# A change to a kernel

A Trainium2 kernel in Tile. Each change is traced through the code before it is run; then its result is given, and at the end why.

## The inputs

From the reference program:

~~~python
D_MODEL = 2048
BATCH = 1
SEQ = 128
DEPTH = 2
DEC_BATCH = 1
DEC_SEQ = 128
PAST_LEN = 128
GRID_W = 64
H_RET = 8
DK_RET = 128
DV_RET = 128
D_RET = H_RET * DV_RET
H_ATT = 8
H_KV = 2
G_ATT = H_ATT // H_KV
DH_ATT = 128
D_ATT = H_ATT * DH_ATT
D_MIX = D_RET + D_ATT
D_IN = 2 * H_RET * DK_RET + 2 * H_RET * DV_RET + H_ATT * DH_ATT + 2 * H_KV * DH_ATT
WINDOW = 128
BLOCK = 128
D_FF = 5632
CONV_W = 3
N_MOD = 6
ROPE_BASE = 10000.0
EPS = 1e-6
NEG_INF = -1e30
kernel_name = "hybrid_retention_swa_prefix_dit_step"
_drawn_inputs = setup_inputs
def setup_inputs(seed: int = 0) -> dict:
    key = jax.random.key(seed)
    ks = jax.random.split(key, 20)
    f32 = jnp.float32
    nrm = lambda k, shape, s: jax.random.normal(k, shape, f32) * s
    base_decay = jnp.log1p(-(2.0 ** (-5.0 - jnp.arange(H_RET, dtype=f32))))
    return {
        "x_prompt": nrm(ks[0], (BATCH, SEQ, D_MODEL), 1.0),
        "x_sample": nrm(ks[1], (DEC_BATCH, DEC_SEQ, D_MODEL), 1.0),
        "cache_k": nrm(ks[2], (DEC_BATCH, DEPTH, H_KV, PAST_LEN, DH_ATT), 1.0),
        "cache_v": nrm(ks[3], (DEC_BATCH, DEPTH, H_KV, PAST_LEN, DH_ATT), 1.0),
        "state_ret": nrm(ks[4], (DEC_BATCH, DEPTH, 2, H_RET, DK_RET, DV_RET), 0.1),
        "c": nrm(ks[5], (DEC_BATCH, D_MODEL), 1.0),
        "c_ctx": nrm(ks[6], (D_MODEL,), 1.0),
        "w_mod": nrm(ks[7], (DEPTH, D_MODEL, N_MOD * D_MODEL), 0.5 * D_MODEL ** -0.5),
        "b_mod": nrm(ks[8], (DEPTH, N_MOD * D_MODEL), 0.02),
        "w_in": nrm(ks[9], (DEPTH, D_MODEL, D_IN), D_MODEL ** -0.5),
        "w_out": nrm(ks[10], (DEPTH, D_MIX, D_MODEL), D_MIX ** -0.5),
        "ret_log_decay": base_decay * (1.0 + nrm(ks[11], (DEPTH, 2, H_RET), 0.05)),
        "ret_gn": 1.0 + nrm(ks[12], (DEPTH, D_RET), 0.02),
        "att_sink": nrm(ks[13], (DEPTH, H_ATT), 0.5),
        "w_up": nrm(ks[14], (DEPTH, D_MODEL, 2 * D_FF), D_MODEL ** -0.5),
        "conv_w": nrm(ks[15], (DEPTH, CONV_W, 2 * D_FF), CONV_W ** -0.5),
        "conv_b": nrm(ks[16], (DEPTH, 2 * D_FF), 0.02),
        "w_down": nrm(ks[17], (DEPTH, D_FF, D_MODEL), D_FF ** -0.5),
        "final_gain": 1.0 + nrm(ks[18], (D_MODEL,), 0.02),
    }
def setup_inputs(seed=0):
    import zlib
    import numpy as np
    out = dict(_drawn_inputs(seed))
    spreads = {}
    factors = {'cache_k': 2.903,
     'state_ret': 2.98,
     'ret_gn': 8.0,
     'att_sink': 8.0,
     'conv_b': 7.386,
     'final_gain': 2.843}
    for name, (base, spread) in spreads.items():
        noise = np.random.default_rng([zlib.crc32(name.encode()), seed]).standard_normal(out[name].shape)
        drawn = base * np.exp(spread * noise) if base else spread * noise
        out[name] = __import__('jax').numpy.asarray(drawn.astype(out[name].dtype))
    for name, factor in factors.items():
        out[name] = (out[name] * factor).astype(out[name].dtype)
    return out
~~~

## The kernel

This version passes the check below.

~~~python
from collections import deque
from contextlib import ExitStack
import concourse.bass as bass
import concourse.tile as tile
from concourse import mybir
from concourse._compat import with_exitstack
F32 = mybir.dt.float32
F32R = mybir.dt.float32r
BF16 = mybir.dt.bfloat16
AF = mybir.ActivationFunctionType
ALU = mybir.AluOpType
AX = mybir.AxisListType
P = 128
D = 2048
KC = D // P
DEPTH = 2
NH = 8
FF = 5632
FC = FF // P
EPS = 1e-6
SCALE = 128 ** -0.5
PIECE = 8
UNIT = 8
MUNIT = 16
LOOK = 3
RAWB = 5
MODB = 3
THIRDS = ((0, 16), (16, 16), (32, 12))
_C = {}
_n = 0
for _name, _w in (("ident", 128), ("bmod", DEPTH * 96), ("perm", 128), ("cos", 128), ("sin", 128), ("diff", 128),
                  ("idx", 4), ("convw", DEPTH * 3 * 2 * FC),
                  ("convb", DEPTH * 2 * FC), ("gn", DEPTH * NH), ("gain", KC), ("sink", DEPTH * NH),
                  ("lgd", DEPTH * 2 * NH)):
    _C[_name] = (_n, _w)
    _n += _w
NCST = _n
WIDE = 8
WNAME = {"kv": "w_in", "q": "w_in", "ret": "w_in", "out": "w_out", "up": "w_up", "down": "w_down"}
def build_work():
    groups, items = [], []
    def add(kind, l, ns, kcs, **kw):
        groups.append(dict(kind=kind, l=l, ns=ns, kcs=kcs, key=f"{WNAME[kind]}{l}", parts=1, **kw))
        return len(groups) - 1
    def item(gi, kcs, part=0, major=0):
        order = [(i, kc) for kc in kcs[:major] for i in range(4)]
        order += [(i, kc) for i in range(4) for kc in kcs[major:]]
        items.append(dict(g=gi, order=order, part=part))
    def duo(ga, gb):
        order = [(i, kc) for kc in full[:12] for i in range(8)]
        order += [(i + k, kc) for i in range(0, 8, 2) for k in range(2) for kc in full[12:]]
        items.append(dict(g=ga, gb=gb, order=order, part=0))
    full = list(range(KC))
    mix = list(range(8, 16)) + list(range(8))
    for l in range(DEPTH):
        heads = [add("kv", l, [40, 41, 42, 43], full)]
        heads += [add("q", l, [32 + 4 * g + i for i in range(4)], full, g=g) for g in range(2)]
        heads += [add("ret", l, [h, 8 + h, 16 + h, 24 + h], full, h=h) for h in range(NH)]
        if l == 0:
            for q in range(3):
                for gi in heads[:WIDE]:
                    groups[gi]["parts"] = 4
                    item(gi, full[4 * q:4 * q + 4], q)
            for i in (0, 1, 2, 8, 3, 4, 9, 5, 6, 7, 10):
                item(heads[i], full[12:] if i < WIDE else full, 3 if i < WIDE else 0)
        else:
            duo(heads[0], heads[1])
            for gi in heads[2:]:
                item(gi, full)
        for j in range(4):
            item(add("out", l, [4 * j + i for i in range(4)], mix), mix, major=12 if j == 0 else 0)
        for t, (c0, nc_) in enumerate(THIRDS):
            for c in range(c0, c0 + nc_, 2):
                gi = add("up", l, [c, FC + c, c + 1, FC + c + 1], full, c=c, c0=c0)
                if c == 2:
                    duo(gi - 1, gi)
                elif c > 2:
                    item(gi, full)
            kcs = list(range(nc_))
            for j in range(4):
                gi = add("down", l, [4 * j + i for i in range(4)], kcs, c0=c0, last=t == len(THIRDS) - 1)
                item(gi, kcs, major=nc_ - 4 if j == 0 else 0)
    pieces, units, length = [], [], {}
    for it in items:
        g = groups[it["g"]]
        key = g["key"]
        for a in range(0, len(it["order"]), PIECE):
            if not units or units[-1]["key"] != key or units[-1]["n"] == UNIT:
                if units:
                    pieces[-1]["lastp"] = True
                units.append(dict(key=key, n=0, off=length.get(key, 0), tiles=[]))
            u = units[-1]
            tiles = it["order"][a:a + PIECE]
            pieces.append(dict(u=len(units) - 1, a=u["n"], it=it, first=a == 0, tiles=tiles, lastp=False))
            base = g.get("c0", 0) if g["kind"] == "down" else 0
            ns = g["ns"] + (groups[it["gb"]]["ns"] if "gb" in it else [])
            u["tiles"] += [(base + kc, ns[n]) for n, kc in tiles]
            u["n"] += PIECE
            length[key] = length.get(key, 0) + PIECE
    pieces[-1]["lastp"] = True
    return groups, items, pieces, units, length
MU = KC * KC // MUNIT
PESEQ = [(0, 2), (0, 3)]
QSTART = [(0, 1 - i // 2, b) for b in range(4) for i in (0, 2)]
QMID = [(1, 2, 1), (1, 2, 2), (1, 2, 3)]
QNORM = {("up", 0): (0, 5, 0), ("kv", 1): (1, 2, 0), ("up", 1): (1, 5, 0)}
QSEQ = QSTART + QMID + list(QNORM.values())
DVESEQ = [(l, v, u) for l, v, n in ((0, 4, 0), (0, 5, 4), (1, 1, 0), (1, 0, 0), (1, 4, 0), (1, 3, 0), (1, 5, 4))
          for u in range(n, KC)]
DSHARE = {"kv": 0.38, "q": 0.38, "ret": 0.38, "out": 0.42, "up": 0.36, "down": 0.42}
@with_exitstack
def body(ctx: ExitStack, tc: tile.TileContext, io):
    nc = tc.nc
    groups, items, pieces, units, _ = build_work()
    events = []
    mods = [("mod", (l, v, u)) for l, v in PESEQ for u in range(MU)]
    mods += [("modq", (*q, h)) for q in QMID for h in range(MU // 4)]
    dots = [(*d, k) for d in DVESEQ for k in range(2)]
    issued = [0, 0]
    gstart = {}
    for j, p in enumerate(pieces):
        g = groups[p["it"]["g"]]
        gstart.setdefault((g["kind"], g["l"]), j)
        g.setdefault("first", j)
    def mod_event():
        if issued[0] < len(mods):
            events.append(mods[issued[0]])
            issued[0] += 1
    def dot_event():
        if issued[1] < len(dots):
            l, v, u, k = dots[issued[1]]
            events.append(("dot", (l, v, u, k)))
            if (u, k) == (KC - 1, 1):
                events.append(("dend", (l, v)))
            issued[1] += 1
    ahead = 3 * 2 * WIDE
    knots = [(ahead - 5, 0), (gstart["out", 0], 3 * MU // 2), (gstart["up", 0] - 6, 2 * MU), (gstart["kv", 1] + 16, 2 * MU),
             (gstart["out", 1] - 2, 11 * MU // 4)]
    def quota(j, knots):
        if j <= knots[0][0]:
            return 0
        for (a, x), (b, y) in zip(knots, knots[1:]):
            if j <= b:
                return x + (y - x) * (j - a) // (b - a)
        return knots[-1][1]
    first_use = {0: "kv", 1: "kv", 2: "out", 3: "up", 4: "up", 5: "down"}
    due = [gstart[first_use[v], l] - 6 for l, v, u, k in dots]
    room = [0.0] * len(pieces)
    for j, p in enumerate(pieces):
        g = groups[p["it"]["g"]]
        ends = any(gstart[k] - 6 < j <= gstart[k] + 12 for k in QNORM)
        if not ends:
            if j >= gstart["out", 0]:
                room[j] = DSHARE[g["kind"]]
            elif j >= ahead or j >= 2 * WIDE and j % (2 * WIDE) >= 11:
                room[j] = 0.3
    plan, credit, nd = [0] * len(pieces), 0.0, 0
    for j in range(len(pieces)):
        while nd < len(dots) and due[nd] <= j:
            plan[j], nd = plan[j] + 1, nd + 1
        rate = max([sum(x <= d for x in due[nd:]) / max(sum(room[j:d]), 0.1) for d in sorted(set(due[nd:]))], default=0)
        credit = min(credit + room[j] * rate, 2.0)
        if room[j] and nd < len(dots) and (nd % 2 or credit >= 1):
            plan[j], credit, nd = 1, credit - 1, nd + 1
        if j + 1 < len(pieces) and room[j] and not room[j + 1] and nd % 2:
            plan[j], nd = plan[j] + 1, nd + 1
    def startup(b, i):
        for h in range(MU // 8):
            events.append(("modq", (0, 1 - i // 2, b, MU // 8 * (i % 2) + h)))
    for i in range(4):
        startup(0, i)
        if i == 1:
            events.append(("norm1", None))
        if i == 2:
            events.append(("norm2", None))
    events.append(("hu", (0, 0, range(0, 4))))
    events.append(("fin", None))
    events.append(("presplit", 1))
    events.append(("h", (0, 0, range(0, 4))))
    events.append(("presplit", LOOK))
    events.append(("tables", 0))
    nq = 2 * WIDE
    for j, p in enumerate(pieces):
        g = groups[p["it"]["g"]]
        kind, l = g["kind"], g["l"]
        if "gb" in p["it"] and p["first"]:
            w = 0 if kind == "kv" else 1
            start = j
            q = QNORM[kind, l]
            events.append(("modq", (*q, 1)))
            events.append(("norm1", None))
            for h in range(2, 4):
                events.append(("modq", (*q, h)))
            events.append(("norm2", None))
            for k in range(2):
                events.append(("h", (l, w, range(k, k + 1))))
            chunks = deque(range(2, KC))
        for (k, n), q in QNORM.items():
            if j == gstart[k, n] - 4:
                events.append(("modq", (*q, 0)))
        hs = []
        if "gb" in p["it"]:
            if (j - start) % 3 != 2:
                for _ in range(2):
                    if chunks:
                        hs.append(chunks.popleft())
            if hs:
                hs = (l, w, hs)
        events.append(("piece", (j, hs)))
        if j < 3 * nq:
            q, i = divmod(j, nq)
            if i in (0, 4, 7, 10):
                startup(q + 1, (0, 4, 7, 10).index(i))
            if i == 11:
                events.append(("fin", None))
            if i in (11, 13):
                events.append(("h2", (0, 0, 4 * q + i - 7)))
        if j >= ahead - 5 and not hs and issued[0] + 1 < quota(j, knots):
            mod_event()
            mod_event()
        for _ in range(plan[j]):
            dot_event()
    events.append(("norm1", None))
    events.append(("norm2", None))
    loads = {"main": [("main", i) for i in range(len(units))], "mod": []}
    def need(key):
        if key not in loads["mod"]:
            loads["mod"].append(key)
    for ev, arg in events:
        if ev in ("mod", "modq"):
            need((ev, arg))
        elif ev == "dot":
            need(("dot", arg[:3]))
    one = ctx.enter_context(tc.tile_pool(name="one", bufs=1))
    wp = ctx.enter_context(tc.tile_pool(name="wp", bufs=RAWB))
    vp = ctx.enter_context(tc.tile_pool(name="vp", bufs=MODB))
    sp_ = ctx.enter_context(tc.tile_pool(name="split", bufs=LOOK + 1))
    gp = ctx.enter_context(tc.tile_pool(name="grp", bufs=11))
    tp = ctx.enter_context(tc.tile_pool(name="tmp", bufs=1))
    ps_m = ctx.enter_context(tc.tile_pool(name="ps_m", bufs=5, space=bass.MemoryType.PSUM))
    ps_x = ctx.enter_context(tc.tile_pool(name="ps_x", bufs=2, space=bass.MemoryType.PSUM))
    ps_d = ctx.enter_context(tc.tile_pool(name="ps_d", bufs=1, space=bass.MemoryType.PSUM))
    cst = one.tile([P, NCST], F32, name="cst")
    xT = one.tile([P, KC, 256], F32, name="xT")
    hT = one.tile([P, KC, 512], F32R, name="hT")
    sc = one.tile([P, 2 * KC + 30], F32, name="sc")
    ones = one.tile([P, P], F32, name="ones")
    mean = one.tile([P, 1], F32, name="mean")
    mhalf = one.tile([P, 2], F32, name="mhalf")
    acc = one.tile([P, 2, D], F32, name="cbc")
    hua = one.tile([P, 4, 256], F32, name="hua")
    ssq = one.tile([P, 256], F32, name="ssq")
    rb = one.tile([P, 256], F32, name="rb")
    KT = one.tile([P, 2, 3, P], F32, name="KT")
    vtok = one.tile([P, 3, 2, P], F32, name="vtok")
    Dt = one.tile([P, NH, P], F32, name="Dt")
    dec = one.tile([P, 4, NH], F32, name="dec")
    def C(name, lo=0, n=None):
        o, w = _C[name]
        n = w - lo if n is None else n
        return cst[:, o + lo:o + lo + n]
    ident = C("ident")
    def aux():
        return ps_x.tile([P, 512], F32, tag="x", name="aux")
    modT = {}
    raw, nload, held = {}, {"main": 0, "mod": 0}, {"main": 0, "mod": 0}
    def pump():
        while nload["mod"] < len(loads["mod"]) and held["mod"] < MODB:
            key = loads["mod"][nload["mod"]]
            t = vp.tile([P, MUNIT * P], F32, tag="vec", name="vec")
            src = io["w_" + key[0]]
            if key[0] == "dot":
                at = (DVESEQ.index(key[1]),)
            else:
                at = ((PESEQ if key[0] == "mod" else QSEQ).index(key[1][:-1]), key[1][-1])
            for i in at:
                src = src[i]
            nc.sync.dma_start(t, src)
            raw[key] = t
            nload["mod"] += 1
            held["mod"] += 1
        while nload["main"] < len(units) and held["main"] < RAWB and nload["mod"] >= MU // 2:
            i = nload["main"]
            u = units[i]
            n = u["n"] * P
            t = wp.tile([P, UNIT * P], F32, tag="raw", name="raw")
            src = io[u["key"]][u["off"] * P * P:(u["off"] + u["n"]) * P * P]
            nc.sync.dma_start(t[:, :n], src.rearrange("(p f) -> p f", p=P))
            raw["main", i] = t
            nload["main"] += 1
            held["main"] += 1
    def done(key):
        held["main" if key[0] == "main" else "mod"] -= 1
        del raw[key]
        pump()
    md = [None]
    for l in range(DEPTH):
        modT[l] = one.tile([P, 6, KC, 2], F32, tag="modT", name="modT", bufs=2)
    def new_mod():
        md[0] = ps_d.tile([P, 512], F32, name="md")
    def close_mod(ps, l, v, b=None):
        mod_fin()
        ev = tp.tile([P, 512], F32, tag="t2", name="mev", bufs=4)
        nc.scalar.copy(ev, ps)
        def fin(ps):
            if b is None:
                dst = modT[l][:, v, :, :]
                bias = C("bmod", l * 96 + v * KC, KC).rearrange("p (j c) -> p c j", j=4)
                nc.vector.tensor_tensor(dst.rearrange("p (j c) s -> p c j s", j=4),
                                        ps.rearrange("p (c j s) -> p c j s", c=4, j=4)[:, :, :, 0:2],
                                        bias.unsqueeze(3).to_broadcast([P, 4, 4, 2]), op=ALU.add)
            else:
                dst = modT[l][:, v, 4 * b:4 * b + 4, :]
                nc.vector.tensor_reduce(dst, ps.rearrange("p (c j s) -> p c s j", c=4, j=4)[:, :, 0:2, :], axis=AX.X,
                                        op=ALU.add)
                bias = C("bmod", l * 96 + v * KC + 4 * b, 4)
                nc.vector.tensor_tensor(dst, dst, bias.unsqueeze(2).to_broadcast([P, 4, 2]), op=ALU.add)
            if v in (1, 4):
                nc.vector.tensor_scalar_add(dst, dst, 1.0)
        pend.append((fin, ev))
    def emit_modq(l, v, b, h):
        key = ("modq", (l, v, b, h))
        t = raw[key]
        if h == 0:
            new_mod()
        nk = 4 * KC // MU
        for i in range(nk):
            kc = nk * h + i
            j = kc % 4
            nc.tensor.matmul(md[0][32 * j:32 * j + 32, :], sc[:, 2 * kc:2 * kc + 32], t[:, 512 * i:512 * i + 512],
                             start=kc < 4, stop=kc >= 12)
        done(key)
        if h == MU // 4 - 1:
            close_mod(md[0], l, v, b)
    def emit_mod(l, v, u):
        key = ("mod", (l, v, u))
        t = raw[key]
        if u == 0:
            new_mod()
        for j in range(4):
            nc.tensor.matmul(md[0][32 * j:32 * j + 32, :], sc[:, 2 * u:2 * u + 32], t[:, 512 * j:512 * j + 512],
                             start=u == 0, stop=u == MU - 1)
        done(key)
        if u == MU - 1:
            close_mod(md[0], l, v)
    def emit_dot(l, v, u, k):
        key = ("dot", (l, v, u))
        nc.vector.scalar_tensor_tensor(hua.rearrange("p c t -> p (c t)").bitcast(BF16), raw[key], 1.0, acc[:, k, :],
                                       op0=ALU.mult, op1=ALU.mult, accum_out=modT[l][:, v, u, k:k + 1])
        if k == 1:
            done(key)
    def end_dots(l, v):
        u = min(d[2] for d in DVESEQ if d[:2] == (l, v))
        dst = modT[l][:, v, u:, :]
        bias = C("bmod", l * 96 + v * KC + u, KC - u)
        nc.vector.tensor_tensor(dst, dst, bias.unsqueeze(2).to_broadcast([P, KC - u, 2]), op=ALU.add)
        if v in (1, 4):
            nc.vector.tensor_scalar_add(dst, dst, 1.0)
    def cond_task():
        nc.scalar.dma_start(acc, io["cb"])
        for _ in range(4):
            yield
        for k in range(2):
            for i in range(2):
                c = acc[:, k, 1024 * i:1024 * i + 1024]
                nc.scalar.activation(c, c, AF.Silu)
            yield
    pend = []
    def mod_fin():
        if not pend:
            return
        fin, ev = pend.pop()
        ps = aux()
        for i in range(4):
            nc.tensor.transpose(ps[:, P * i:P * i + P], ev[:, P * i:P * i + P], ident)
        fin(ps)
    side = deque()
    def step_side():
        mod_fin()
        while side:
            t = side[0]
            if len(side) > 1 and t[1] and side[1][1] and t[2] > side[1][2] + 3:
                t = side[1]
            try:
                next(t[0])
                t[2] += 1
                return
            except StopIteration:
                side.remove(t)
    def add_side(task, twin=False):
        side.append([task, twin, 0])
    hi_t, lo_t = {}, {}
    nsplit = [0]
    def split_upto(n):
        while nsplit[0] < min(n, len(pieces)):
            j = nsplit[0]
            p = pieces[j]
            key = ("main", p["u"])
            r = raw[key][:, p["a"] * P:(p["a"] + PIECE) * P]
            hi = sp_.tile([P, PIECE * P], F32R, tag="hi", name="hi")
            lo = sp_.tile([P, PIECE * P], F32R, tag="lo", name="lo")
            nc.scalar.copy(hi, r)
            nc.vector.tensor_tensor(lo, r, hi.bitcast(F32), op=ALU.subtract)
            hi_t[j], lo_t[j] = hi, lo
            if p["lastp"]:
                done(key)
            nsplit[0] += 1
    def square(kc):
        x = xT[:, kc, :]
        if kc == 0:
            nc.scalar.activation(ssq, x, AF.Square)
        else:
            t = tp.tile([P, 256], F32, tag="t1", name="sq", bufs=3)
            nc.scalar.activation(t, x, AF.Square)
            if kc == KC - 1:
                diag[0] = t
            else:
                nc.vector.tensor_tensor(ssq, ssq, t, op=ALU.add)
    def chunks(t):
        return t.rearrange("p s (k t) -> p (s k) t", t=256)
    def square_out(kc):
        square(kc)
        nc.scalar.activation(chunks(acc)[:, kc, :], xT[:, kc, :], AF.Copy, scale=C("gain", kc, 1))
    def once(f, *args):
        f(*args)
        yield
    diag = [None]
    def norm1():
        ps = aux()
        for s in range(2):
            for t in (ssq, diag[0]):
                nc.tensor.matmul(ps[:, s:s + 1], t[:, P * s:P * s + P], mean, start=t is ssq, stop=t is not ssq)
        ms = tp.tile([P, 2], F32, tag="ms", name="ms")
        nc.vector.tensor_scalar_add(ms, ps[:, 0:2], EPS)
        rs = tp.tile([P, 2], F32, tag="rs", name="rs")
        nc.gpsimd.tensor_tensor(rs, ms, mhalf, op=ALU.pow)
        dg = tp.tile([P, 256], F32, tag="t1", name="dg", bufs=3)
        nc.vector.tensor_scalar_mul(dg[:, 0:P], ident, rs[:, 0:1])
        nc.scalar.activation(dg[:, P:256], ident, AF.Copy, scale=rs[:, 1:2])
        diag[0] = dg
    def norm2():
        ps = aux()
        nc.tensor.matmul(ps[:, 0:256], ones, diag[0], start=True, stop=True)
        nc.scalar.copy(rb, ps[:, 0:256])
        return ps
    hu = {}
    def emit_hu(l, w, kcs, ahead=True):
        m = modT[l]
        for kc in kcs:
            if ahead:
                u = hua[:, kc % 4, :]
            else:
                u = tp.tile([P, 256], F32, tag="t1", name="hu", bufs=3)
            hu[kc] = u
            for s in range(2):
                a = slice(P * s, P * s + P)
                nc.vector.scalar_tensor_tensor(u[:, a], xT[:, kc, a], m[:, 3 * w + 1, kc, s:s + 1], rb[:, a],
                                               op0=ALU.mult, op1=ALU.mult)
    def emit_h2(l, w, kc, between=lambda: None):
        m = modT[l]
        t = tp.tile([P, 2, 256], F32, tag="t2", name="ht", bufs=4)
        nc.vector.tensor_tensor(t, xT[:, kc:kc + 2, :], rb.unsqueeze(1).to_broadcast([P, 2, 256]), op=ALU.mult)
        between()
        for i in range(2):
            for s in range(2):
                a = slice(P * s, P * s + P)
                nc.scalar.activation(t[:, i, a], t[:, i, a], AF.Identity, bias=m[:, 3 * w, kc + i, s:s + 1],
                                     scale=m[:, 3 * w + 1, kc + i, s:s + 1])
        hi = hT[:, kc:kc + 2, 0:256]
        nc.scalar.copy(hi, t)
        nc.vector.tensor_tensor(hT[:, kc:kc + 2, 256:512], t, hi.bitcast(F32), op=ALU.subtract)
    def emit_h(l, w, kcs, between=None):
        m = modT[l]
        emit_hu(l, w, [kc for kc in kcs if kc not in hu], ahead=False)
        us = [hu.pop(kc) for kc in kcs]
        if between:
            between()
        for kc, u in zip(kcs, us):
            for s in range(2):
                a = slice(P * s, P * s + P)
                sh = m[:, 3 * w, kc, s:s + 1]
                nc.scalar.activation(hT[:, kc, a], u[:, a], AF.Identity, bias=sh)
        for kc, u in zip(kcs, us):
            for s in range(2):
                a = slice(P * s, P * s + P)
                sh = m[:, 3 * w, kc, s:s + 1]
                nc.vector.scalar_tensor_tensor(hT[:, kc, 256 + P * s:384 + P * s], u[:, a], sh,
                                               hT[:, kc, a].bitcast(F32), op0=ALU.add, op1=ALU.subtract)
    cur = {}
    def emit_piece(j):
        p = pieces[j]
        it = p["it"]
        gi = it["g"]
        g = groups[gi]
        if g["parts"] > 1:
            wide_piece(j, p, gi, g)
            return
        if "gb" in it:
            duo_piece(j, p, it)
            return
        if p["first"]:
            cur.clear()
            cur["ps"] = [None] * 4
            cur["n"] = [0] * 4
        nk = len(it["order"]) // 4
        fin = []
        c = cur["n"]
        for i, (n, kc) in enumerate(p["tiles"]):
            single = g["ns"][n] >= KC - 2 and last_add(g)
            if halves(j, g):
                src = Y(kc) if g["kind"] == "down" else hT[:, kc, :]
                if cur["ps"][n] is None:
                    cur["ps"][n] = ps_m.tile([P, 512], F32, tag="m", name="acc")
                out = cur["ps"][n]
                c[n] += 1
                nc.tensor.matmul(out, hi_t[j][:, P * i:P * i + P], src, start=c[n] == 1, stop=False,
                                 skip_group_check=True)
                nc.tensor.matmul(out[:, 0:256], lo_t[j][:, P * i:P * i + P], src[:, 0:256], start=False,
                                 stop=c[n] == nk, skip_group_check=True)
                if c[n] == nk:
                    fin.append((n, out, single))
                continue
            b = n if single else n // 2 * 2
            if cur["ps"][b] is None:
                cur["ps"][b] = ps_m.tile([P, 512], F32, tag="m", name="acc")
            out = cur["ps"][b][:, 256 * (n - b):256 * (n - b) + 256]
            c[n] += 1
            src = Y(kc) if g["kind"] in ("out", "down") else hT[:, kc, :]
            triple(out, j, i, src, c[n] == 1 and n == b, c[n] == nk)
            if c[n] == nk and (single or n % 2 == 1):
                fin.append((n, cur["ps"][b], single))
            if i == PIECE // 2 - 1 and len(side) > 1:
                step_side()
        del hi_t[j], lo_t[j]
        for n, ps, single in fin:
            if halves(j, g):
                if n % 2 == 0:
                    cur["r"] = tp.tile([P, 512], F32, tag="t2", name="r", bufs=4)
                r = cur["r"][:, 256 * (n % 2):256 * (n % 2) + 256]
                t = tp.tile([P, 256], F32, tag="t1", name="tb", bufs=3)
                nc.scalar.copy(t, ps[:, 256:512])
                nc.vector.tensor_tensor(r, ps[:, 0:256], t, op=ALU.add)
                if single:
                    evac_one(g, g["ns"][n], r)
                elif n % 2 == 1:
                    evac(gi, g, n, cur["r"])
            elif single:
                evac_one(g, g["ns"][n], ps)
            else:
                evac(gi, g, n, ps)
        run_later()
    def wide_piece(j, p, gi, g):
        n0, part = p["tiles"][0][0], p["it"]["part"]
        ps = ps_m.tile([P, 512], F32, tag="m", name="acc")
        for i, (n, kc) in enumerate(p["tiles"]):
            out = ps[:, 256 * (n - n0):256 * (n - n0) + 256]
            k = kc % 4
            triple(out, j, i, hT[:, kc, :], k == 0, k == 3)
            if i == PIECE // 2 - 1 and len(side) > 1:
                step_side()
        del hi_t[j], lo_t[j]
        if part == 0:
            if n0 == 0:
                grp[gi] = gp.tile([P, 4, 256], F32, tag="g4", name="grp")
            nc.scalar.copy(grp[gi][:, n0:n0 + 2, :], ps.rearrange("p (n t) -> p n t", n=2))
        else:
            r = grp[gi][:, n0:n0 + 2, :]
            nc.vector.tensor_tensor(r, ps.rearrange("p (n t) -> p n t", n=2), r, op=ALU.add)
        if part == g["parts"] - 1 and n0 == 2:
            start_task(gi, g)
    def triple(out, j, i, src, first, last):
        hi, lo = (t[j][:, P * i:P * i + P] for t in (hi_t, lo_t))
        nc.tensor.matmul(out, hi, src[:, 0:256], start=first, stop=False, skip_group_check=True)
        nc.tensor.matmul(out, hi, src[:, 256:512], start=False, stop=False, skip_group_check=True)
        nc.tensor.matmul(out, lo, src[:, 0:256], start=False, stop=last, skip_group_check=True)
    def duo_piece(j, p, it):
        if p["first"]:
            cur.clear()
            cur["ps"] = [ps_m.tile([P, 512], F32, tag="m", name="acc") for _ in range(4)]
        for i, (n, kc) in enumerate(p["tiles"]):
            out = cur["ps"][n // 2][:, 256 * (n % 2):256 * (n % 2) + 256]
            triple(out, j, i, hT[:, kc, :], kc == 0 and n % 2 == 0, kc == KC - 1)
        del hi_t[j], lo_t[j]
        n, kc = p["tiles"][-1]
        if kc == KC - 1:
            gi = it["gb"] if n >= 4 else it["g"]
            evac(gi, groups[gi], n % 4, cur["ps"][n // 2])
        run_later()
    def start_task(gi, g):
        kind, l, r = g["kind"], g["l"], grp.pop(gi)
        if kind == "kv":
            add_side(kv_task(l, r))
        elif kind == "q":
            add_side(q_task(l, g["g"], r))
        elif kind == "ret":
            add_side(ret_task(l, g["h"], r), True)
    ytile = {}
    def Y(kc, new=False):
        if new and kc // 2 not in ytile:
            ytile[kc // 2] = gp.tile([P, 2, 512], F32R, tag="g4", name="ypair")
        return ytile[kc // 2][:, kc % 2, :]
    grp = {}
    later, fresh = [], []
    def run_later():
        for t in list(later):
            if next(t, None) is None:
                later.remove(t)
        later.extend(fresh)
        fresh.clear()
    def halves(j, g):
        return g["l"] == DEPTH - 1 and g["kind"] in ("up", "down") and g["first"] >= gstart["down", DEPTH - 1]
    def last_add(g):
        return g["kind"] == "out" or g["kind"] == "down" and g["last"]
    def evac_one(g, nt, ps):
        l, v = g["l"], 2 if g["kind"] == "out" else 5
        for s in range(2):
            a = slice(P * s, P * s + P)
            nc.vector.scalar_tensor_tensor(xT[:, nt, a], ps[:, a], modT[l][:, v, nt, s:s + 1], xT[:, nt, a],
                                           op0=ALU.mult, op1=ALU.add)
        fresh.append(once(square_out if g["kind"] == "down" and l == DEPTH - 1 else square, nt))
        if nt == KC - 1:
            ytile.clear()
    def evac(gi, g, n, ps):
        kind, l = g["kind"], g["l"]
        pv = ps.rearrange("p (n t) -> p n t", n=2)
        if kind == "up":
            c = g["c"] + n // 2
            fresh.append(ffn_pair(l, pv, c, c - g["c0"]))
        elif kind in ("kv", "q", "ret"):
            if n == 1:
                grp[gi] = gp.tile([P, 4, 256], F32, tag="g4", name="grp")
            nc.scalar.copy(grp[gi][:, n - 1:n + 1, :], pv)
            if n == 3:
                start_task(gi, g)
        else:
            nt = g["ns"][n - 1]
            v = 2 if kind == "out" else 5
            t = tp.tile([P, 512], F32, tag="t2", name="gx", bufs=4)
            tv = t.rearrange("p (n t) -> p n t", n=2)
            for i in range(2):
                for s in range(2):
                    nc.scalar.activation(tv[:, i, P * s:P * s + P], pv[:, i, P * s:P * s + P], AF.Copy,
                                         scale=modT[l][:, v, nt + i, s:s + 1])
            nc.vector.tensor_tensor(xT[:, nt:nt + 2, :], tv, xT[:, nt:nt + 2, :], op=ALU.add)
            for i in range(2):
                if last_add(g):
                    fresh.append(once(square_out if kind == "down" and l == DEPTH - 1 else square, nt + i))
            if nt + 1 == KC - 1:
                ytile.clear()
            if nt == 0 and kind == "down" and g["last"] and l + 1 < DEPTH:
                add_side(layer_tables(l + 1))
    def ffn_pair(l, pv, c, ca):
        o = []
        cv = tp.tile([P, 2, 2, P], F32, tag="t2", name="cv", bufs=4)
        for k in range(2):
            f = c + k * FC
            src = pv[:, k, :].rearrange("p (s t) -> p s t", s=2)
            t = cv[:, k, :, :]
            w = C("convw", (l * 3 + 1) * 2 * FC + f, 1)
            nc.scalar.activation(t, src, AF.Identity, bias=C("convb", l * 2 * FC + f, 1), scale=w)
        yield True
        for k in range(2):
            f = c + k * FC
            src = pv[:, k, :].rearrange("p (s t) -> p s t", s=2)
            t = cv[:, k, :, :]
            w = [C("convw", (l * 3 + j) * 2 * FC + f, 1) for j in range(3)]
            nc.vector.scalar_tensor_tensor(t[:, :, 1:P], src[:, :, 0:P - 1], w[0], t[:, :, 1:P],
                                           op0=ALU.mult, op1=ALU.add)
            nc.vector.scalar_tensor_tensor(t[:, :, 0:P - 1], src[:, :, 1:P], w[2], t[:, :, 0:P - 1],
                                           op0=ALU.mult, op1=ALU.add)
            o.append(t.rearrange("p s t -> p (s t)"))
        yield True
        nc.scalar.activation(o[0], o[0], AF.Silu)
        nc.vector.tensor_tensor(o[1], o[0], o[1], op=ALU.mult)
        yield True
        split_act(ca, o[1])
    def split_act(kc, src):
        y = Y(kc, True)
        nc.scalar.copy(y[:, 0:256], src)
        nc.vector.tensor_tensor(y[:, 256:512], src, y[:, 0:256].bitcast(F32), op=ALU.subtract)
    def layer_tables(l):
        for d in range(2):
            lg = C("lgd", (2 * l + d) * NH, NH)
            nc.vector.tensor_scalar_mul(dec[:, d, :], lg, C("idx", d, 1))
            nc.vector.tensor_scalar_mul(dec[:, 2 + d, :], lg, C("idx", 2 + d, 1))
        nc.scalar.activation(dec, dec, AF.Exp)
        nc.vector.tensor_scalar_mul(dec[:, 2:4, :], dec[:, 2:4, :], SCALE)
        yield
        for h in range(NH):
            t = tp.tile([P, 256], F32, tag="t1", name="dtmp", bufs=3)[:, 0:P]
            nc.vector.tensor_scalar(Dt[:, h, :], C("diff"), 0.0, C("lgd", 2 * l * NH + h, 1), op0=ALU.max,
                                    op1=ALU.mult)
            nc.vector.tensor_scalar(t, C("diff"), 0.0, C("lgd", (2 * l + 1) * NH + h, 1), op0=ALU.min,
                                    op1=ALU.mult)
            nc.vector.tensor_tensor(Dt[:, h, :], Dt[:, h, :], t, op=ALU.subtract)
            yield
        nc.scalar.activation(Dt, Dt, AF.Exp)
        nc.vector.tensor_tensor(Dt, Dt, ident.unsqueeze(1).to_broadcast([P, NH, P]), op=ALU.add)
        yield
    def rope(dst, src, n):
        ps = aux()
        v = ps[:, 0:n * P].rearrange("p (n t) -> p n t", n=n)
        nc.tensor.matmul(v, C("perm"), src, start=True, stop=True)
        t = tp.tile([P, 4, P], F32, tag="t2", name="rt", bufs=4)[:, 0:n, :]
        nc.vector.tensor_tensor(t, v, C("sin").unsqueeze(1).to_broadcast([P, n, P]), op=ALU.mult)
        nc.vector.tensor_tensor(dst, src, C("cos").unsqueeze(1).to_broadcast([P, n, P]), op=ALU.mult)
        nc.vector.tensor_tensor(dst, dst, t, op=ALU.add)
    def kv_task(l, r):
        nc.scalar.dma_start(KT[:, :, 2, :], io["cache_kT"][l])
        nc.scalar.dma_start(vtok[:, 2, :, :], io["cache_v"][l])
        yield
        nc.scalar.dma_start(io["new_kT"][l], r[:, 0:2, 0:P])
        nc.scalar.dma_start(io["new_vT"][l], r[:, 2:4, 0:P])
        rope(KT[:, :, 1, :], r[:, 0:2, P:256], 2)
        nc.scalar.copy(KT[:, :, 0, :], r[:, 0:2, 0:P])
        ps = aux()
        for s in range(2):
            for k in range(2):
                nc.tensor.transpose(ps[:, (2 * s + k) * P:(2 * s + k + 1) * P], r[:, 2 + k, P * s:P * s + P], ident)
        nc.scalar.copy(vtok[:, 0:2, :, :], ps.rearrange("p (s k d) -> p s k d", s=2, k=2))
        yield
    def q_task(l, g, r):
        yield
        rope(r[:, :, P:256], r[:, :, P:256], 4)
        yield
        batches = ((0, range(4)), (1, range(2)), (1, range(2, 4)))
        prs = {}
        def scores(j):
            s, heads = batches[j]
            nh = len(heads)
            nb = 4 // nh
            ps = aux()
            for i, h in enumerate(heads):
                rhs = KT[:, g, 0, :] if s == 0 else KT[:, g, 1:3, :]
                nc.tensor.matmul(ps[:, i * nb * P:(i + 1) * nb * P], r[:, h, P * s:P * s + P], rhs,
                                 start=True, stop=True)
            sv = ps.rearrange("p (h k) -> p h k", h=nh)
            st = tp.tile([P, 5, 4], F32, tag="st", name="st", bufs=2)
            mx, es, sm, rc, nm = (st[:, i, 0:nh] for i in range(5))
            sink = C("sink", l * NH + 4 * g + heads[0], nh)
            nc.vector.tensor_reduce(mx, sv, axis=AX.X, op=ALU.max)
            nc.vector.scalar_tensor_tensor(mx, mx, SCALE, sink, op0=ALU.mult, op1=ALU.max)
            nc.vector.tensor_tensor(es, sink, mx, op=ALU.subtract)
            nc.vector.tensor_scalar_mul(nm, mx, -1.0)
            pr = tp.tile([P, 512], F32, tag="t2", name="pr", bufs=4)
            pv = pr.rearrange("p (h k) -> p h k", h=nh)
            nc.scalar.activation(es, es, AF.Exp)
            for i in range(nh):
                nc.scalar.activation(pv[:, i, :], sv[:, i, :], AF.Exp, bias=nm[:, i:i + 1], scale=SCALE,
                                     accum_out=sm[:, i:i + 1])
            prs[j] = pr, pv, sm, es, rc, nh, nb
        def norm(j):
            pr, pv, sm, es, rc, nh, nb = prs[j]
            nc.vector.tensor_tensor(sm, sm, es, op=ALU.add)
            nc.vector.reciprocal(rc, sm)
            nc.vector.tensor_tensor(pv, pv, rc.unsqueeze(2).to_broadcast([P, nh, nb * P]), op=ALU.mult)
            prs[j] = pr
        def flip(j):
            pr = prs.pop(j)
            ps = aux()
            for i in range(4):
                nc.tensor.transpose(ps[:, P * i:P * i + P], pr[:, P * i:P * i + P], ident)
            pt = tp.tile([P, 512], F32, tag="t2", name="pt", bufs=4)
            nc.scalar.copy(pt, ps)
            prs[j, "t"] = pt
        def mix(j):
            s, heads = batches[j]
            nh = len(heads)
            nb = 4 // nh
            ps = aux()
            o = ps[:, 0:nh * P].rearrange("p (h t) -> p h t", h=nh)
            ptv = prs.pop((j, "t")).rearrange("p (h b t) -> p h b t", h=nh, b=nb)
            for b in range(nb):
                nc.tensor.matmul(o, vtok[:, s + b, g, :], ptv[:, :, b, :], start=b == 0, stop=b == nb - 1)
            for i in range(0, nh, 2):
                c = 8 + 4 * g + heads[i]
                Y(c, True)
                yt = ytile[c // 2]
                hi = yt[:, :, P * s:P * s + P]
                nc.scalar.copy(hi, o[:, i:i + 2, :])
                nc.vector.tensor_tensor(yt[:, :, 256 + P * s:384 + P * s], o[:, i:i + 2, :], hi.bitcast(F32),
                                        op=ALU.subtract)
        for step in ([(scores, 0)], [(scores, 1)], [(norm, 0)], [(norm, 1)], [(flip, 0)], [(scores, 2), (mix, 0)],
                     [(flip, 1), (norm, 2)], [(mix, 1)], [(flip, 2)], [(mix, 2)]):
            for f, j in step:
                f(j)
            yield
    s0 = {}
    horder = []
    for it in items:
        g = groups[it["g"]]
        if g["kind"] == "ret" and it["part"] == g["parts"] - 1:
            horder.append((g["l"], g["h"]))
    def load_s0(i):
        if i >= len(horder):
            return
        l, h = horder[i]
        s0[l, h] = gp.tile([P, 2, P], F32, tag="s0", name="s0", bufs=2)
        nc.scalar.dma_start(s0[l, h], io["state"][l, h])
    def ret_task(l, h, r):
        yield
        q, k, v = (r[:, i, :] for i in range(3))
        ps = aux()
        for s in range(2):
            a = slice(P * s, P * s + P)
            nc.tensor.matmul(ps[:, a], k[:, a], q[:, a], start=True, stop=True)
            nc.tensor.transpose(ps[:, 256 + P * s:384 + P * s], v[:, a], ident)
        ra = tp.tile([P, 4, P], F32, tag="t2", name="ra", bufs=4)
        st, vt = ra[:, 0:2, :], ra[:, 2:4, :]
        nc.vector.scalar_tensor_tensor(st, ps[:, 0:256].rearrange("p (s t) -> p s t", s=2), SCALE,
                                       Dt[:, h, :].unsqueeze(1).to_broadcast([P, 2, P]), op0=ALU.mult, op1=ALU.mult)
        nc.scalar.copy(vt, ps[:, 256:512].rearrange("p (s t) -> p s t", s=2))
        ps2 = aux()
        nc.tensor.transpose(ps2[:, 0:P], k[:, 0:P], ident)
        rk = tp.tile([P, 4, P], F32, tag="t2", name="rk", bufs=4)
        kt, vd = rk[:, 0, :], rk[:, 1:3, :]
        nc.scalar.copy(kt, ps2[:, 0:P])
        nc.scalar.activation(r[:, 3, :], r[:, 3, :], AF.Silu)
        yield
        for d in range(2):
            nc.vector.tensor_scalar_mul(vd[:, d, :], vt[:, 0, :], dec[:, 2 + d, h:h + 1])
        ps = aux()
        for s in range(2):
            nc.tensor.matmul(ps[:, P * s:P * s + P], st[:, s, :], vt[:, s, :], start=True, stop=True)
        nc.tensor.matmul(ps[:, 256:512], q[:, P:256], s0[l, h], start=True, stop=True)
        ro = tp.tile([P, 4, P], F32, tag="t2", name="ro", bufs=4)
        o, kv = ro[:, 0:2, :], ro[:, 2:4, :]
        load_s0(horder.index((l, h)) + 2)
        nc.scalar.copy(o, ps[:, 0:256].rearrange("p (s t) -> p s t", s=2))
        for d in range(2):
            nc.vector.scalar_tensor_tensor(o[:, 1, :], ps[:, 256 + P * d:384 + P * d], dec[:, d, h:h + 1], o[:, 1, :],
                                           op0=ALU.mult, op1=ALU.add)
        yield
        ps = aux()
        nc.tensor.matmul(ps[:, 0:256], kt, vd, start=True, stop=True)
        nc.scalar.copy(kv, ps[:, 0:256].rearrange("p (s t) -> p s t", s=2))
        nc.scalar.dma_start(io["new_state"][l, h], kv)
        bs = tp.tile([P, 2, 6], F32, tag="bs", name="bs")
        ag = tp.tile([P, 2, 2], F32, tag="ag", name="ag")
        rs = tp.tile([P, 2], F32, tag="grs", name="grs")
        for s in range(2):
            nc.vector.bn_stats(bs[:, s, :], o[:, s, :])
        for s in range(2):
            nc.vector.bn_aggr(ag[:, s, :], bs[:, s, :])
        nc.vector.tensor_scalar_add(rs, ag[:, :, 1], EPS)
        nc.gpsimd.tensor_tensor(rs, rs, mhalf, op=ALU.pow)
        yield
        for s in range(2):
            nc.vector.tensor_scalar(o[:, s, :], o[:, s, :], ag[:, s, 0:1], rs[:, s:s + 1], op0=ALU.subtract,
                                    op1=ALU.mult)
        yield
        ps = aux()
        for s in range(2):
            nc.tensor.transpose(ps[:, P * s:P * s + P], o[:, s, :], ident)
        yf = tp.tile([P, 256], F32, tag="t1", name="ry", bufs=3)
        nc.vector.scalar_tensor_tensor(yf, ps[:, 0:256], C("gn", l * NH + h, 1), r[:, 3, :], op0=ALU.mult,
                                       op1=ALU.mult)
        split_act(h, yf)
        yield
    with tc.manual_schedule():
        nc.gpsimd.memset(sc, 0.0)
        nc.sync.dma_start(sc[:, 0:2 * KC], io["cc"])
        pump()
        early = _C["perm"][0]
        nc.scalar.dma_start(cst[:, :early], io["cst"][:, :early])
        for i in range(2):
            nc.scalar.dma_start(xT[:, 8 * i:8 * i + 8, :], io["xT"][:, 8 * i:8 * i + 8, :])
        nc.gpsimd.memset(ones, 1.0)
        nc.gpsimd.memset(mean, 1.0 / D)
        nc.gpsimd.memset(mhalf, -0.5)
        nc.scalar.activation(sc[:, 0:2 * KC], sc[:, 0:2 * KC], AF.Silu)
        for kc in range(KC):
            square(kc)
        for ev, arg in events:
            if ev == "mod":
                emit_mod(*arg)
            elif ev == "dot":
                emit_dot(*arg)
            elif ev == "dend":
                end_dots(*arg)
            elif ev == "modq":
                emit_modq(*arg)
            elif ev == "presplit":
                split_upto(arg)
            elif ev == "fin":
                mod_fin()
            elif ev == "norm1":
                while later or fresh:
                    run_later()
                norm1()
                mod_fin()
            elif ev == "norm2":
                norm2()
            elif ev == "tables":
                nc.scalar.dma_start(cst[:, early:], io["cst"][:, early:])
                load_s0(0)
                load_s0(1)
                add_side(layer_tables(arg))
                add_side(cond_task())
            elif ev == "hu":
                emit_hu(*arg)
            elif ev == "h2":
                emit_h2(*arg)
            elif ev == "h":
                emit_h(*arg)
            else:
                j, hs = arg
                if hs:
                    emit_h2(hs[0], hs[1], hs[2][0], lambda: split_upto(j + LOOK + 1))
                else:
                    split_upto(j + LOOK + 1)
                emit_piece(j)
                step_side()
        for i, (a, b) in enumerate(((0, 1), (1, 4), (4, 8), (8, 12), (12, 16))):
            nc.vector.tensor_tensor(xT[:, a:b, :], chunks(acc)[:, a:b, :],
                                    rb.unsqueeze(1).to_broadcast([P, b - a, 256]), op=ALU.mult)
            (nc.sync, nc.scalar)[i % 2].dma_start(io["yT"][:, a:b, :], xT[:, a:b, :])
def layout(inputs):
    import numpy as np
    a = {k: np.asarray(v) for k, v in inputs.items()}
    f = np.float32
    arrays = {}
    groups, _, _, units, length = build_work()
    for key, n in length.items():
        arrays[key] = np.empty(n * P * P, f)
    tiled = {}
    for u in units:
        key = u["key"]
        if key not in tiled:
            w = a[key[:-1]][int(key[-1])]
            tiled[key] = w.reshape(w.shape[0] // P, P, w.shape[1] // P, P)
        t = tiled[key][[k for k, _ in u["tiles"]], :, [n for _, n in u["tiles"]], :]
        arrays[key][u["off"] * P * P:(u["off"] + u["n"]) * P * P] = t.transpose(1, 0, 2).reshape(-1)
    wm = a["w_mod"].reshape(DEPTH, MU // 4, 4 * KC // MU, P, 6, 4, 512)
    arrays["w_modq"] = np.stack([wm[l, :, :, :, v, b].transpose(0, 2, 1, 3).reshape(MU // 4, P, MUNIT * P) for l, v, b in QSEQ])
    wm = a["w_mod"].reshape(DEPTH, MU, KC // MU, P, 6, D)
    arrays["w_mod"] = np.stack([wm[l, :, :, :, v].transpose(0, 2, 1, 3).reshape(MU, P, MUNIT * P) for l, v in PESEQ])
    wm = a["w_mod"].reshape(DEPTH, D, 6, KC, P)
    arrays["w_dot"] = np.stack([wm[l, :, v, u].T for l, v, u in DVESEQ])
    arrays["cb"] = np.ascontiguousarray(np.broadcast_to(np.stack([a["c_ctx"].reshape(D), a["c"].reshape(D)]), (P, 2, D)))
    xp = a["x_prompt"].reshape(P, KC, P).transpose(2, 1, 0)
    xs = a["x_sample"].reshape(P, KC, P).transpose(2, 1, 0)
    arrays["xT"] = np.ascontiguousarray(np.concatenate([xp, xs], axis=2))
    arrays["cache_kT"] = np.ascontiguousarray(a["cache_k"][0].transpose(0, 3, 1, 2))
    arrays["cache_v"] = np.ascontiguousarray(a["cache_v"][0].transpose(0, 2, 1, 3))
    arrays["state"] = np.ascontiguousarray(a["state_ret"][0].transpose(0, 2, 3, 1, 4))
    cst = np.zeros((P, NCST), f)
    def put(name, v):
        o, w = _C[name]
        cst[:, o:o + w] = np.asarray(v, f).reshape(P, w)
    i = np.arange(P)
    put("ident", np.eye(P))
    j = i % 64
    perm = np.zeros((P, P))
    low = j < 32
    perm[i[low] + 32, i[low]] = -1.0
    perm[i[~low] - 32, i[~low]] = 1.0
    put("perm", perm)
    inv = f(10000.0) ** (-np.arange(32, dtype=f) / f(32))
    ang_r = (i // 64).astype(f)[:, None] * inv
    ang_c = (i % 64).astype(f)[:, None] * inv
    ang = np.concatenate([ang_r, ang_r, ang_c, ang_c], axis=1)
    put("cos", np.cos(ang).T)
    put("sin", np.sin(ang).T)
    put("diff", i[None, :] - i[:, None])
    put("idx", np.stack([i + 1, P - i, P - 1 - i, i], axis=1))
    put("bmod", a["b_mod"].reshape(DEPTH * 96, P).T)
    put("convw", a["conv_w"].reshape(-1, P).T)
    put("convb", a["conv_b"].reshape(-1, P).T)
    put("gn", a["ret_gn"].reshape(-1, P).T)
    put("gain", a["final_gain"].reshape(-1, P).T)
    put("sink", np.broadcast_to(a["att_sink"].reshape(-1), (P, DEPTH * NH)))
    put("lgd", np.broadcast_to(a["ret_log_decay"].reshape(-1), (P, DEPTH * 2 * NH)))
    arrays["cst"] = cst
    cc = np.stack([a["c_ctx"].reshape(KC, P).T, a["c"].reshape(KC, P).T], axis=2)
    arrays["cc"] = np.ascontiguousarray(cc.reshape(P, 2 * KC))
    return arrays
OUTS = {
    "yT": (P, KC, 256),
    "new_kT": (DEPTH, P, 2, P),
    "new_vT": (DEPTH, P, 2, P),
    "new_state": (DEPTH, NH, P, 2, P),
}
def kernel(**inputs):
    import numpy as np
    import concourse.bacc as bacc
    from concourse.bass_utils import run_bass_kernel_spmd
    nc = bacc.Bacc("TRN2", target_bir_lowering=False, num_devices=1, dynamic_dma_scratch_size=1024)
    arrays = {f"in_{k}": v for k, v in layout(inputs).items()}
    io = {}
    for k, v in arrays.items():
        io[k[3:]] = nc.dram_tensor(k, v.shape, mybir.dt.from_np(v.dtype), kind="ExternalInput").ap()
    for k, s in OUTS.items():
        io[k] = nc.dram_tensor(f"out_{k}", s, F32, kind="ExternalOutput").ap()
    with tile.TileContext(nc) as tc:
        body(tc, io)
    r = run_bass_kernel_spmd(nc, [arrays], core_ids=[0])
    res = {k: np.asarray(r.results[0][f"out_{k}"]) for k in OUTS}
    y = res["yT"].transpose(2, 1, 0).reshape(256, D)
    nk = res["new_kT"].transpose(0, 2, 3, 1)[None]
    nv = res["new_vT"].transpose(0, 2, 3, 1)[None]
    ns = res["new_state"].transpose(0, 3, 1, 2, 4)[None]
    out = (y[None, :P], y[None, P:], nk, nv, ns)
    return tuple(np.ascontiguousarray(o) for o in out)
~~~

## The check

Each version is built for the chip and then run in the instruction-level simulator with its race detector on. The run must end, and the outputs must be finite and agree with the reference within bounds. A version can fail by a data race, a semaphore race, a deadlock, NaN or inf, wrong values, a read of memory that it has not written, or a refusal by the build. The simulator fills memory that was never written with NaN and refuses most reads of bytes that still belong to an earlier tile. Tile gives a tile its slot at its first write; tiles of one tag take their slots in the order in which the code first writes them, while other ready work may be reordered; a deadlock over slots is found when the kernel is built.

## Change 1, to the kernel above

~~~diff
--- before.py
+++ after.py
@@ -102,12 +102,12 @@
 MU = KC * KC // MUNIT
 PESEQ = [(0, 2), (0, 3)]
 QSTART = [(0, 1 - i // 2, b) for b in range(4) for i in (0, 2)]
-QMID = [(1, 2, 1), (1, 2, 2), (1, 2, 3)]
+QMID = []
 QNORM = {("up", 0): (0, 5, 0), ("kv", 1): (1, 2, 0), ("up", 1): (1, 5, 0)}
 QSEQ = QSTART + QMID + list(QNORM.values())
-DVESEQ = [(l, v, u) for l, v, n in ((0, 4, 0), (0, 5, 4), (1, 1, 0), (1, 0, 0), (1, 4, 0), (1, 3, 0), (1, 5, 4))
+DVESEQ = [(l, v, u) for l, v, n in ((0, 4, 0), (0, 5, 4), (1, 1, 0), (1, 0, 0), (1, 2, 4), (1, 4, 0), (1, 3, 0), (1, 5, 4))
           for u in range(n, KC)]
-DSHARE = {"kv": 0.38, "q": 0.38, "ret": 0.38, "out": 0.42, "up": 0.36, "down": 0.42}
+DSHARE = {"kv": 0.5, "q": 0.5, "ret": 0.5, "out": 0.5, "up": 0.32, "down": 0.42}
 @with_exitstack
 def body(ctx: ExitStack, tc: tile.TileContext, io):
     nc = tc.nc
@@ -134,8 +134,7 @@
                 events.append(("dend", (l, v)))
             issued[1] += 1
     ahead = 3 * 2 * WIDE
-    knots = [(ahead - 5, 0), (gstart["out", 0], 3 * MU // 2), (gstart["up", 0] - 6, 2 * MU), (gstart["kv", 1] + 16, 2 * MU),
-             (gstart["out", 1] - 2, 11 * MU // 4)]
+    knots = [(ahead - 5, 0), (gstart["out", 0], 3 * MU // 2), (gstart["up", 0] - 6, 2 * MU)]
     def quota(j, knots):
         if j <= knots[0][0]:
             return 0
@@ -153,7 +152,7 @@
             if j >= gstart["out", 0]:
                 room[j] = DSHARE[g["kind"]]
             elif j >= ahead or j >= 2 * WIDE and j % (2 * WIDE) >= 11:
-                room[j] = 0.3
+                room[j] = 0.4
     plan, credit, nd = [0] * len(pieces), 0.0, 0
     for j in range(len(pieces)):
         while nd < len(dots) and due[nd] <= j:
@@ -237,8 +236,8 @@
     sp_ = ctx.enter_context(tc.tile_pool(name="split", bufs=LOOK + 1))
     gp = ctx.enter_context(tc.tile_pool(name="grp", bufs=11))
     tp = ctx.enter_context(tc.tile_pool(name="tmp", bufs=1))
-    ps_m = ctx.enter_context(tc.tile_pool(name="ps_m", bufs=5, space=bass.MemoryType.PSUM))
-    ps_x = ctx.enter_context(tc.tile_pool(name="ps_x", bufs=2, space=bass.MemoryType.PSUM))
+    ps_m = ctx.enter_context(tc.tile_pool(name="ps_m", bufs=4, space=bass.MemoryType.PSUM))
+    ps_x = ctx.enter_context(tc.tile_pool(name="ps_x", bufs=3, space=bass.MemoryType.PSUM))
     ps_d = ctx.enter_context(tc.tile_pool(name="ps_d", bufs=1, space=bass.MemoryType.PSUM))
     cst = one.tile([P, NCST], F32, name="cst")
     xT = one.tile([P, KC, 256], F32, name="xT")
~~~

### Trace

1. The hunks in order.
 - `QMID = []`: `QSEQ` drops from 14 to 11 entries, so `w_modq` and the `mods` list shrink.
 - `DVESEQ` gains `(1, 2, 4)`: 12 more vectors (u = 4..15), 24 more dot events, and a longer `w_dot`.
 - `DSHARE` and the `room[j] = 0.4` line alter only the pacing of dot events.
 - `knots` loses its last two points, which touches `quota` and the use of the `md` bank.
 - `ps_m` goes from 5 to 4 buffers and `ps_x` from 2 to 3, with `ps_d` still 1. Tag "m" has 4 banks and tag "x" has 3.

2. Coverage of `modT[1][:, 2]`. `QNORM["kv", 1]` is `(1, 2, 0)`, so `close_mod` with b = 0 writes columns 0..3. The new dots write u = 4..15 through `accum_out=modT[l][:, v, u, k:k + 1]`. `end_dots(1, 2)` computes u = 4 and adds the bias over 12 columns; v = 2 takes no +1, as in `close_mod`. The sixteen columns are each produced once.

3. Timing of those dots. `first_use[2]` is "out", so their due piece is `gstart["out", 1] - 6`. The due values stay non-decreasing: up 0, down 0, kv 1, kv 1, out 1, up 1, up 1, down 1. The loop `while nd < len(dots) and due[nd] <= j` therefore emits all 24 before the first layer-1 "out" evacuation. `dend` fires at `(u, k) == (KC - 1, 1)`. This closes.

4. Host side. `w_dot` is stacked over `DVESEQ` and indexed by `DVESEQ.index(key[1])`, while `w_modq` is stacked over `QSEQ` and indexed by `QSEQ.index`. Both come from the same lists, and `QNORM` and `QSTART` supply every remaining modq key. Each vector slot stays `[P, 2048]`.

5. Quota. With `mods` = 32 entries, the condition is `issued[0] + 1 < quota`. Before the last knot, issued can reach 30. At `gstart["up", 0] - 6` the quota is 32 and 31 < 32 emits the last two. The `modq (0, 5, 0, 0)` at `gstart["up", 0] - 4` calls `new_mod` afterwards, so it does not cut into an open group. Later the quota stays 32 and 33 < 32 is false.

6. Does earlier dot pacing read `acc` too soon? Dots need `room`, nonzero first at j = 27. `layer_tables` needs ten yields and `cond_task` six steps. At two steps per wide piece while both are queued, the second task starts at piece 5 and ends by piece 9. `acc` is filled and passed through Silu well before 27. The final reuse of `acc` by `square_out` follows `gstart["down", 1] - 6`, where all dots are forced. A dot half open holds one of the three `vec` slots; the next key in load order is still among the first two unfinished, so `raw[key]` exists.

7. Bank total: 4 + 3 + 1 = 8, the number of 2 KiB banks. `aux()` users only gain a slot. Remaining question: does any point need five "m" banks at once?

8. Duo pieces: `cur["ps"]` holds four tiles, all written in the first piece (kc = 0, n = 0..7). They follow either out j = 3 or down j = 3 of layer 0. There `evac` and `evac_one` emit every read of the old banks inside `emit_piece`. Four banks suffice on entry. On exit, pairs finish at pieces 12, 13, 14 and 15 of the duo. In `up`, `ffn_pair` reads pair 0 at pieces 13 and 14, and pair 1 at 14 and 15. The next item's first tile at piece 16 finds two free slots. This closes.

9. Layer-0 `down` j = 0 has `major=12`, but without `halves` it uses banks b = 0 and b = 2 only. Adding one bank left from the last `up` pair gives 3. This closes too.

10. Layer-1 `down` j = 0 of the first third. `halves` requires `g["first"] >= gstart["down", DEPTH - 1]`; this group's first piece is equal to it, so it is true. Its order starts `[(i, kc) for kc in kcs[:major] for i in range(4)]`, so its first piece, call it J, has tiles (0,0), (1,0), (2,0), (3,0), (0,1), ... In the halves branch `cur["ps"][n] is None` for each n, so four separate "m" tiles get their first write within piece J.

11. What remains live from J-1? That is the last piece of the `up` group c = 14, whose first piece precedes `gstart["down", 1]`, so it is not halved. At n = 3 `evac` runs `fresh.append(ffn_pair(l, pv, c, c - g["c0"]))`, with `pv` a view of the PSUM bank itself. `run_later` at J-1 only moves it from `fresh` to `later`. The first read (`nc.scalar.activation(t, src, ...)`) is emitted by `run_later` at the end of piece J. The two `scalar_tensor_tensor` reads of `src` are emitted at the end of J+1. The bank is therefore held across piece J: 1 + 4 = 5 banks, which the old `bufs=5` matched exactly and 4 does not.

12. Might the wait resolve itself, since the readers do not need piece J? Follow the queues in code order, inside `tc.manual_schedule()`. The PE reaches the matmul for n = 3, kc = 0 of piece J and waits for the old bank. The ACT read at the end of J can run. Before the DVE reads come the lines of piece J+1: `split_upto(j + LOOK + 1)` splits piece J+4. Its `hi` and `lo` tiles have `LOOK + 1` = 4 slots, held by J, J+1, J+2 and J+3. The slot wanted is that of J, whose last reader is a matmul of piece J behind the blocked one. So the DVE `nc.vector.tensor_tensor(lo, r, hi.bitcast(F32), ...)` of J+4 waits for the PE.

13. The DVE reads of the old bank stand behind that subtraction. The Trainium skill's TensorE page says matmuls start and complete in program order and that ACT and DVE queues are strict FIFO. The cycle is: PE matmul (n = 3, piece J) -> DVE conv reads emitted after J+1 -> DVE split of J+4 -> PE matmuls of piece J. A scheduler free to hoist the conv reads over the split could break it. The behaviour of `manual_schedule` is not printed, but its name and the hand-ordered emission point to code order.

14. Later halved `up` groups evacuate at once through `nc.scalar.copy(t, ps[:, 256:512])` and the add into `r`, so the later `down` j = 0 items need only four. The single bad place is the first layer-1 `down` piece.

15. Weighing: the modulation changes hold together, and the PSUM total fits. The one fault is the fifth "m" bank demanded at the layer-1 up-to-down boundary, with its release queued behind a split that needs the blocked matmuls. No wrong data is produced first, since the slot wait holds the write back. The forecast is a slot deadlock, probably found when the kernel is built; the doubt left is whether ready work may pass the stalled split.

Verdict before the run: it deadlocks (chance of passing: 17 in 100).

### Result

The version deadlocked.

~~~text
DeadlockException: Deadlock detected!
Tile acc_21256 (needed by I-21257, InstMatmult from kernel.py::515) is waiting for a slot of tag 'm' of pool 'ps_m' (bufs=4); all of that tag's slots are held by acc_21114, acc_21247, acc_21250, acc_21253.
Tile hi_21270 (needed by I-21272, InstTensorCopy from kernel.py::401) is waiting for a slot of tag 'hi' (without tag= or offset=, a tile's tag is its name) of pool 'split' (bufs=4); all of that tag's slots are held by hi_21142, hi_21176, hi_21208, hi_21241.
Tile raw_21274 (needed by I-21275, InstDMACopy from kernel.py::287) is waiting for a slot of tag 'raw' (without tag= or offset=, a tile's tag is its name) of pool 'wp' (bufs=5); all of that tag's slots are held by raw_21112, raw_21146, raw_21180, raw_21212, raw_21245.
If the tiles on a line above must be live at the same time, raise bufs= for their tag or give some of them another tag.
  line 994, in kernel: with tile.TileContext(nc) as tc:
~~~

## Trying a fix

Steps 10 to 13 found this fault: `acc_21256` is the fourth bank of piece J, `acc_21247`, `acc_21250` and `acc_21253` are its first three, and `acc_21114` is the `up` bank whose DVE reads have not run. The `hi_21270` line is the split of J+4, stuck behind J's matmuls.

~~~diff
--- before.py
+++ after.py
@@ -608,5 +608,5 @@
         fresh.clear()
     def halves(j, g):
-        return g["l"] == DEPTH - 1 and g["kind"] in ("up", "down") and g["first"] >= gstart["down", DEPTH - 1]
+        return g["l"] == DEPTH - 1 and g["kind"] in ("up", "down") and g["first"] > gstart["down", DEPTH - 1]
     def last_add(g):
         return g["kind"] == "out" or g["kind"] == "down" and g["last"]
~~~

With `>`, the first layer-1 `down` group takes the `triple` path, as layer 0 does: two banks plus the old `up` bank make three of four. `split_act` fills both halves of `Y`, so the added product reads written data. Later halved groups follow evacuations read within their own piece. `ps_m` stays at 4 and `ps_x` at 3. The remaining risk is a hidden second fault in the longer dot plan; that weighs little. Chance of passing: 88 in 100.

The patched version passed the check.

The run confirms that three banks at this boundary fit `bufs=4` and that no second fault was hidden; the patched version was not run on a chip. The patch cures the fault for the check and gives up the halved path for one `down` group. "the added product" is false: `halves` forms the same three products, its first matmul spanning all 512 columns. `triple` spends one more matmul per weight tile.

## Why change 1 failed

The deciding rule is that a bank of tag `m` stays held until the last read of its tile has run, and that tiles of the tag are first written in code order. The slots come from the `ps_m` line; the lifetimes come from `ffn_pair` and `run_later`, and the four banks of piece J from `halves` with the order that `major` gives. Before the change, `bufs=5` covered the four halved tiles and the one bank still to be read.

On a chip. The build stops while the instructions are being ordered, so no program exists and nothing reaches a chip.

The trace in hindsight. The forecast was right. Steps 10 to 13 decided it, and they hold. The recounts agree: 1 + 4 = 5 tiles, 4 + 3 + 1 = 8 banks, 14 to 11 `QSEQ` entries, 24 added dots. Step 9 is slightly loose: `major=nc_ - 4` gives 12 for the first two thirds and 8 for the last, which leaves its count of three banks unchanged. The message names the `hi` copy of the split in step 12; the `lo` subtraction of that step reads the tile that this copy writes. Step 13 rested on a guess about `manual_schedule`; the result fits it, since the conv reads did not free the bank in time. The patched version keeps the modulation changes and the new bank shares, which supports steps 2 to 9 and step 14.

To carry over. When a change takes a buffer from a PSUM tag, count the live tiles at each boundary between item kinds, adding banks whose last read is deferred by a generator to those the next item's first piece writes. Then check whether the deferred read is emitted behind work, such as a split here, that needs the blocked matmuls.
